# A change to a kernel

A Trainium2 kernel in raw Bass. Each change is traced through the code before it is run; then its result is given, and at the end why.

## The inputs

From the reference program:

~~~python
D_MODEL = 1024
BATCH = 1
SEQ = 256
DEPTH = 1
PLE_DIM = 256
EPS = 1e-6
RET_HEADS = 4
RET_DK = 128
RET_DV = 128
RET_CHUNK = 128
SWA_HEADS = 8
SWA_KV_HEADS = 2
SWA_GROUP = SWA_HEADS // SWA_KV_HEADS
SWA_HD = 64
WINDOW = 128
N_GROUPS = 4
EXPERTS_PER_GROUP = 8
N_EXPERTS = N_GROUPS * EXPERTS_PER_GROUP
EXPERT_FF = 256
TOP_K = 2
RET_QK = RET_HEADS * RET_DK
RET_V = RET_HEADS * RET_DV
SWA_Q = SWA_HEADS * SWA_HD
SWA_KV = SWA_KV_HEADS * SWA_HD
IN_SPLITS = (RET_QK, RET_QK, RET_V, RET_V, SWA_Q, SWA_KV, SWA_KV, D_MODEL, D_MODEL)
IN_WIDTH = sum(IN_SPLITS)
DEPTH_2 = 2
CTX_LEN = 256
GRID_W = 64
N_BRANCHES = 3
NA_HEADS = 8
NA_HEAD_DIM = 64
NA_WIDTH = NA_HEADS * NA_HEAD_DIM
NA_WIN_H = 8
NA_WIN_W = 16
GM_GROUPS = 4
GM_CHUNK = 128
GM_GROUP_DIM = 128
GM_WIDTH = GM_GROUPS * GM_GROUP_DIM
MLA_HEADS = 8
MLA_Q_RANK = 256
MLA_KV_RANK = 128
MLA_NOPE = 64
MLA_ROPE = 32
MLA_V = 64
MLA_QK = MLA_NOPE + MLA_ROPE
ROPE_AXIS_PAIRS = MLA_ROPE // 4
ROPE_THETA = 10000.0
def setup_inputs(seed=0):
    out = dict(first_inputs(seed))
    for name, value in second_inputs(seed + 1).items():
        if name != "x":
            out[name + "_2"] = value
    return out
def setup_inputs(seed=0):
    import zlib
    import numpy as np
    out = dict(_drawn_inputs(seed))
    spreads = {}
    factors = {'ret_gn_g': 3.67,
     'q_norm_g': 4.237,
     'k_norm_g': 4.325,
     'b_router_group': 3.081,
     'b_router_expert': 2.678,
     'ple_gate_norm_g': 8.0,
     'ple_norm_g': 6.32,
     'ctx_2': 3.168,
     'g_norm1_2': 8.0,
     'g_norm2_2': 5.313,
     'na_q_gain_2': 8.0,
     'na_k_gain_2': 8.0,
     'na_rpb_2': 43.308,
     'gm_ln_g_2': 8.0,
     'gm_ln_b_2': 8.0,
     'gm_b_s_2': 8.0,
     'mla_cq_gain_2': 8.0,
     'mla_ckv_gain_2': 8.0,
     'mla_w_uq_2': 2.936,
     'mla_q_gain_2': 8.0,
     'mla_k_gain_2': 8.0,
     'attn_sinks': 8.0}
    for name, (base, spread) in spreads.items():
        noise = np.random.default_rng([zlib.crc32(name.encode()), seed]).standard_normal(out[name].shape)
        drawn = base * np.exp(spread * noise) if base else spread * noise
        out[name] = jnp.asarray(drawn.astype(out[name].dtype))
    for name, factor in factors.items():
        out[name] = (out[name] * factor).astype(out[name].dtype)
    return out
~~~

## The kernel

This version passes the check below. Parts that the changes do not touch are left out, as marked.

~~~python
from contextlib import ExitStack
import numpy as np
import concourse.bass as bass
from concourse import mybir
F32 = mybir.dt.float32
F32R = mybir.dt.float32r
ALU = mybir.AluOpType
ACT = mybir.ActivationFunctionType
AX = mybir.AxisListType
P = 128
D = 1024
KD = D // P
S = 256
ST = S // P
# ... lines 15 to 18 left out
N_GROUPS, PER_GROUP, FF = 4, 8, 256
N_EXP = N_GROUPS * PER_GROUP
FT = FF // P
# ... lines 22 to 24 left out
MLA_H, MLA_QK, MLA_NOPE, MLA_ROPE, MLA_V = 8, 96, 64, 32, 64
# ... lines 26 to 40 left out
LC_G, LC_B, LC_WS, LC_BS, N_LC = 0, 512, 1024, 1536, 2048
RING = 3
SLOT = 2048
CHUNK = 1024
BUFS = 3
# ... lines 46 to 52 left out
MOD_TILES = 6 * KD
MOD_LATE = 14
MOD_EARLY = 2 * KD
# ... lines 56 to 69 stand in the diff
        self.block_at = {}
        self.block_end = {}
        self.tiles = []
# ... lines 73 to 158 left out
def norms_behind(l, name):
    first, n = {"q": (0, 4), "cq": (4, 2), "u": (6, 4 if l == 0 else 2)}[name]
# ... lines 161 to 165 left out
    at = lambda name, n=512: w[:, C1[name]:C1[name] + n]
# ... lines 167 to 198 left out
        at = lambda name, n=512: w[:, C2[name]:C2[name] + n]
# ... lines 200 to 238 left out
def program(nc, t, out):
    plan = make_plan(t)
    ctx = ExitStack()
    with ctx:
        def sb(name, shape, dtype=F32):
            return ctx.enter_context(nc.sbuf_tensor(name, shape, dtype))
        def views(name, shape, name_r, shape_r):
            place = ExitStack()
            whole = place.enter_context(nc.sbuf_tensor(name, shape, F32))
            place.close()
            return whole, sb(name_r, shape_r, F32R)
# ... lines 250 to 257 stand in the diff
        SQ = sb("SQ", [P, 2, 512])
        SCR, CR = views("SCR", [P, BUFS * 2 * CHUNK], "CR", [P, BUFS, 2, CHUNK])
        R = sb("R", [P, 2, 512])
        TMP = sb("TMP", [P, 2, 512])
        CST = sb("CST", [P, 3, P])
        VEC = sb("VEC", [P, N_VEC])
        LC = sb("LC", [P, N_LC])
        ROPE = sb("ROPE", [P, 2 * S + 2 * MLA_QK])
# ... lines 266 to 268 left out
        JUNK = sb("JUNK", [P, D])
        IDS = sb("IDS", [P, GROUPS_O], mybir.dt.int32)
# ... lines 271 to 290 left out
        PIN = cut(13568, 2, S)
# ... lines 292 to 302 left out
        SC = cut(14336, 2, D)
        ROWS = SQ[:, :, :].rearrange("p a (b n) -> p (a b) n", b=2)
        K0 = RET_H * 384 + SWA_H * 2 * P
        UPPER, SLOTS, LOCAL = BR[:, K0:K0 + P], BR[:, K0 + P:K0 + P + ROUNDS], BR[:, K0 + P + ROUNDS:K0 + P + ROUNDS + 1]
# ... lines 307 to 317 left out
        RX, at = {}, 0
        for name, n in (("logits", 36 * ST), ("equal", 8 * ST), ("best", ST), ("gmax", ST), ("m1", ST), ("m2", ST),
                        ("dist", ST), ("ratio", ST), ("gw", ST), ("s", ST), ("group", N_GROUPS * ST),
                        ("gsub", N_GROUPS * ST), ("gexp", N_GROUPS * ST), ("e8", 8 * ST), ("rest", 8 * ST),
                        ("first", 8 * ST), ("second", 8 * ST), ("in_group", 32 * ST)):
            RX[name] = TMP[:, 1, at:at + n]
            at += n
        PAST = RT[:, 608:608 + 32 * ENOUGH].rearrange("p (j e) -> p j e", j=ENOUGH)
        VALS, WSLOT = SM[:, 296:304].rearrange("p (v t) -> p v t", v=4), SM[:, 304:306]
# ... lines 327 to 332 stand in the diff
        PL = cut(0, KD, S)
        PLSQ = cut(2048, KD, S)
        loaded_in = sem("loaded_in")
# ... lines 336 to 351 left out
                                                 sem("probs_ready"))
        pt_ready, pt_copied, o_ready, o_stored = (sem("pt_ready"), sem("pt_copied"), sem("o_ready"),
# ... lines 354 to 361 stand in the diff
        masks_ready, ranks_ready, rows_ready, rows_copied, ids_ready = (
            sem("masks_ready"), sem("ranks_ready"), sem("rows_ready"), sem("rows_copied"), sem("overflow_ids_ready"))
        h_turned, h_copied = sem("h_turned"), sem("h_copied")
        gather_ready, gathered, slots_copied = sem("gather_ready"), sem("gathered"), sem("slots_copied")
# ... lines 366 to 378 left out
        mw_landed = [sem(f"w_mod_landed{i}") for i in range(2)]
# ... lines 380 to 383 left out
        def lens(l):
            T = 2 * S if l == 0 else S
            return dict(
# ... lines 387 to 389 left out
                MK=BR[:, :].rearrange("p (h n) -> p h n", h=MLA_H),
# ... lines 391 to 406 left out
        def chunk_views(i):
            b, k0, kn, c0, cn = plan.chunks[i]
            _, _, kt, cols = plan.blocks[b]
            src = ring[:, b % RING, 0:kt * cols].rearrange("p (k n) -> p k n", k=kt)[:, k0:k0 + kn, c0:c0 + cn]
            return [src] + [CR[:, i % BUFS, p, 0:kn * cn].rearrange("p (k n) -> p k n", k=kn) for p in range(2)]
# ... lines 412 to 429 stand in the diff
                eng.wait_ge(y_ready, 2 * b + 2)
            else:
# ... lines 432 to 440 stand in the diff
        def gathered_bank(g, dp):
            return PS[:, (3, 0, 1, 2)[dp], :] if g == 0 else XG
# ... lines 443 to 501 left out
        def _(sp):
            for dst, src in ((X[:, :, 0:S], t["xT"].rearrange("(k p) n -> p k n", p=P)),
                             (VEC[:, :], t["vec"]), (CST[:, :, :], t["cst"])):
                sp.dma_start(dst, src).then_inc(loaded_x, 16)
            def wait_used(n):
                kind, count = plan.block_end[plan.blocks[n][0]]
                sp.wait_ge(tile_ready if kind == "tile" else lo_done, count)
            def load_block(n, fresh=False):
                name, src, kt, cols = plan.blocks[n]
                if n >= RING and not fresh:
                    wait_used(n - RING)
                sp.dma_start(ring[:, n % RING, 0:kt * cols].rearrange("p (k n) -> p k n", k=kt),
                             src.rearrange("(k p) n -> p k n", p=P)).then_inc(landed[n % RING], 16)
            for n in range(RING):
# ... lines 516 to 523 stand in the diff
            after_router = plan.tile_at["router1"] + 1
            def load_expert_chunk(n):
                r, c = divmod(n, EXP_CHUNKS)
# ... lines 527 to 529 left out
                elif n < NW:
                    sp.wait_ge(tile_ready, after_router)
                    if n >= 4:
                        sp.wait_ge(h_turned, 2 * ST * (n - 3))
# ... lines 534 to 540 stand in the diff
            n0 = plan.n_before_moe
            for n in range(n0, plan.block_at["w_B0gv0"]):
                if n < n0 + RING:
                    wait_expert_used(sp, EXPERT_CHUNKS - NW + min(n % RING, 1))
                load_block(n, fresh=n < n0 + RING)
            sp.wait_ge(x_ready, 2 * KD)
            sp.dma_start(BR[:, :], t["na_bias"][0]).then_inc(bias_loaded, 16)
            for n in range(plan.block_at["w_B0gv0"], len(plan.blocks)):
                load_block(n)
            for k in range(0, KD, 2):
                sp.wait_ge(x_ready, X_UPDATES - KD + k + 2)
                sp.dma_start(out[k * P:k * P + 2 * P].rearrange("(k p) n -> p k n", p=P), X[:, k:k + 2, 0:S]
                             ).then_inc(stored, 16)
            sp.wait_ge(stored, 16 * KD // 2)
        @block.gpsimd
        def _(gp):
            def load_mod(l, n):
# ... lines 558 to 591 stand in the diff
                gp.dma_start(SCM[st], t["c_rows"][:, st * D:st * D + D]).then_inc(c_between, 16)
            gp.wait_ge(tile_ready, plan.tile_at["B0mix3"] + 1)
            for n in range(MOD_EARLY, MOD_TILES):
                load_mod(0, n)
            gp.wait_ge(tile_ready, plan.tile_at["B0out7"] + 1)
            gp.dma_start(BR[:, 2 * D:4 * D], t["c_rows"]).then_inc(c_again, 16)
            gp.wait_ge(mod_used, MOD_TILES)
            gp.dma_start(LC[:, :], t["lc"][1]).then_inc(lc_loaded, 16)
            for n in range(MOD_TILES):
                load_mod(1, n)
            gp.wait_ge(mod_used, 2 * MOD_TILES)
            gp.dma_start(BR[:, :], t["na_bias"][1]).then_inc(bias1_loaded, 16)
        @block.tensor
        def _(pe):
# ... lines 606 to 640 left out
            def fm3(tile, T, x=None):
                bank = open_tile(tile)
                W = split_weights()
# ... lines 644 to 649 left out
            def fm3_first(tiles, T):
                banks = [open_tile(tile) for tile in tiles]
                W = [split_weights() for _ in tiles]
# ... lines 653 to 659 left out
            def tm3(name, n, cols):
                banks = [open_tile(f"{name}{j}") for j in range(n)]
                for q in range(4):
                    W = split_weights()
# ... lines 664 to 673 left out
            def tm3_small(name, n, cols, bias=None):
                W = split_weights()
# ... lines 676 to 761 left out
            def merge(L, n, T):
                for b in range(n):
                    yh, yl = branch_parts(b, T)
                    for hf in range(2):
                        for j in range(4):
                            fm3(f"{L}gate{b}{hf}{j}", T)
                        for j in range(4):
                            bank = open_tile(f"{L}o{b}{hf}{j}")
                            if j % 2 == 0:
                                W = split_weights()
# ... lines 772 to 800 left out
                fm3(f"rk{j}", S)
            tm3("rv", ST, 512)
# ... lines 803 to 809 stand in the diff
                pe.matmul(bank[:, S:S + P], RK[:, hd, P:S], RQ[:, hd, P:S], start=True, stop=True
                          ).then_inc(tile_ready, 1)
# ... lines 812 to 836 left out
            W = split_weights()
# ... lines 838 to 847 left out
            for i in range(4 * ST):
                if i >= 2 * ST:
                    pe.wait_ge(h_copied, i - 2 * ST + 1)
                j, half = i // 2 % ST, i % 2
# ... lines 852 to 855 left out
                mm.then_inc(h_turned, 1)
# ... lines 857 to 866 left out
            def gather(g, dp):
# ... lines 868 to 880 left out
                mm.then_inc(gathered, 1)
            def gate_up(b):
                if b:
                    pe.wait_ge(hid_copied, b)
                for q in range(4):
# ... lines 886 to 898 stand in the diff
                for v in range(2):
                    for i in range(4):
# ... lines 901 to 904 left out
            def turn_hidden(b):
                pe.wait_ge(hid_done, b + 1)
                for f in range(FT):
                    mm = pe.transpose(GU[:, f * P:f * P + P], HID[:, b % 2, f * P:f * P + P], IDENT)
                mm.then_inc(hid_turned, 1)
            def down(b, half):
                if half == 0:
# ... lines 912 to 914 left out
                if b:
                    pe.wait_ge(y_lo, 2 * b - 1 + half)
                for f in range(FT):
# ... lines 918 to 930 stand in the diff
                pe.wait_ge(y_lo, 2 * b + 2)
                pe.wait_ge(scatter_ready, b + 1)
# ... lines 933 to 939 left out
            for b in range(ROUNDS):
# ... lines 941 to 954 left out
            W = weights("ple")
# ... lines 956 to 966 left out
            for l in range(2):
# ... lines 968 to 1021 left out
                for i in range(2 * MLA_H):
# ... lines 1023 to 1031 left out
                    src = b["MQ"][0:MLA_QK, i, 0:S] if i < MLA_H else b["MK"][0:MLA_QK, i - MLA_H, 0:S]
                    pe.matmul(bank[0:MLA_QK, 0:S], ROT, src, start=True, stop=True).then_inc(tile_ready, 1)
# ... lines 1034 to 1065 left out
        def _(act):
# ... lines 1067 to 1073 left out
            def step(ins):
                c["step"] += 1
                ins.then_inc(act_step, 1)
                act.wait_ge(act_step, c["step"])
            def split(name):
                while c["chunk"] < plan.split_by[plan.tile_at[name]]:
# ... lines 1080 to 1086 left out
                    src, hi, _ = chunk_views(i)
                    act.activation(hi, src, ACT.Copy).then_inc(hi_done, 1)
# ... lines 1089 to 1099 left out
            def norm_square(k, src, sq, x_tiles=None):
# ... lines 1101 to 1104 left out
                act.activation(sq(k), src(k), ACT.Square).then_inc(squares, 1)
# ... lines 1106 to 1110 left out
            def norm_high(T, shift=None, where=NS):
                for k in range(KD):
                    for st in range(T // S):
# ... lines 1114 to 1116 left out
                        if shift is None:
                            act.activation(HH[:, k, at], where[:, k, at], ACT.Copy).then_inc(norm_hi, 1)
# ... lines 1119 to 1121 left out
            def evacuate(name, dst, func=ACT.Copy, M=P, T=512):
                act.activation(dst, bank(name)[0:M, 0:T], func).then_inc(freed["act"], 1)
# ... lines 1124 to 1158 left out
            def merge(L, ys, Y, T):
# ... lines 1160 to 1164 left out
                for b in range(n):
                    for hf in range(2):
                        if L == "B0" and b == 0 and hf:
                            act.wait_ge(c_between, 32)
                            for st in range(2):
                                act.activation(SCM[st], SCM[st], ACT.Silu).then_inc(silu_between, 1)
# ... lines 1171 to 1187 left out
            norm("n_mix", KD, lambda k: X[:, k, 0:S], lambda k: NS[:, k, 0:S], S, 1.0 / D)
            norm_high(S)
            for j in range(4):
                evacuate(f"sq{j}", QK[:, j, :], T=S)
            for j in range(SWA_KV):
# ... lines 1193 to 1199 stand in the diff
            qk = QK.rearrange("p j n -> p (j n)")
            for j in range(4):
# ... lines 1202 to 1234 left out
            def turned(i):
                act.wait_ge(h_turned, i + 1)
# ... lines 1237 to 1250 left out
            def copy_slots(g, dp):
                act.wait_ge(gathered, 4 * g + dp + 1)
                act.activation(XS[:, g % 2, 2 * dp:2 * dp + 2, :].rearrange("p d n -> p (d n)"), gathered_bank(g, dp),
                               ACT.Copy).then_inc(slots_copied, 1)
            def y_high(b, half):
                act.wait_ge(y_ready, 2 * b + half + 1)
                act.activation(YHI[:, half * 512:half * 512 + 512], YB[half], ACT.Copy).then_inc(y_hi, 1)
            for dp in range(4):
                copy_slots(0, dp)
            for b in range(ROUNDS):
                nxt = b // 2 + 1
                wait_expert_used(act, EXP_CHUNKS * b + 3)
# ... lines 1263 to 1268 left out
                if 2 * nxt < ROUNDS:
                    copy_slots(nxt, 2 * (b % 2))
                y_high(b, 0)
                if 2 * nxt < ROUNDS:
                    copy_slots(nxt, 2 * (b % 2) + 1)
                y_high(b, 1)
            wait_expert_used(act, EXPERT_CHUNKS - 1)
            for j in range(8):
# ... lines 1277 to 1282 stand in the diff
            for j in range(8):
                if j == 2:
# ... lines 1285 to 1291 left out
                if j >= 2:
                    norm_square(j - 2, lambda k: X[:, k, :], lambda k: NS[:, k, :], lambda k: f"pleg{k}")
            for l in range(2):
# ... lines 1295 to 1333 left out
                act.activation(rs, rs, ACT.Exp, scale=-0.5).then_inc(gv_rstd, 1)
# ... lines 1335 to 1370 left out
                if l == 0:
                    act.wait_ge(c_again, 16)
                    act.activation(SC2, SC2, ACT.Silu).then_inc(silu_again, 1)
# ... lines 1374 to 1395 left out
        def _(dve):
# ... lines 1397 to 1404 left out
            def step(ins):
                c["step"] += 1
                ins.then_inc(dve_step, 1)
                dve.wait_ge(dve_step, c["step"])
            def split(name):
                while c["chunk"] < plan.split_by[plan.tile_at[name]]:
                    c["chunk"] += 1
                    dve.wait_ge(hi_done, c["chunk"])
                    src, hi, lo = chunk_views(c["chunk"] - 1)
                    dve.tensor_tensor(lo, src, hi, ALU.subtract).then_inc(lo_done, 1)
# ... lines 1415 to 1431 left out
            def norm(n, src, dst, T, gain, r=0):
                wait_rstd()
                for k in range(n):
                    dve.scalar_tensor_tensor(out=dst(k), in0=src(k), scalar=gain(k), in1=R[:, r, 0:T],
                                             op0=ALU.mult, op1=ALU.mult).then_inc(normed, 1)
                c["normed"] += n
            def norm_split(T, gain, shift=None, where=NS):
                wait_rstd()
                parts = [(st, k) for k in range(KD) for st in range(T // S)]
                def scale(st, k):
                    at = slice(st * S, st * S + S)
                    dve.scalar_tensor_tensor(out=where[:, k, at], in0=X[:, k, at], scalar=gain(st, k), in1=R[:, 0, at],
                                             op0=ALU.mult, op1=ALU.mult).then_inc(scaled, 1)
# ... lines 1445 to 1464 left out
            def attention(units):
                u0 = c["unit"]
                c["unit"] += len(units)
                def maxima(u):
# ... lines 1469 to 1472 left out
                    if x["sink"] is None:
                        dve.tensor_reduce(nm, s, AX.X, ALU.max, negate=True).then_inc(negmax, 1)
                        return
                    step(dve.tensor_reduce(m, s, AX.X, ALU.max))
                    dve.tensor_scalar(nm, m, x["sink"], -1.0, ALU.max, ALU.mult).then_inc(negmax, 1)
# ... lines 1478 to 1497 left out
            def merge(L, ys, Y, T):
# ... lines 1499 to 1504 left out
                for b in range(n):
# ... lines 1506 to 1515 left out
                    for hf in range(2):
# ... lines 1517 to 1521 left out
                        for j in range(4):
# ... lines 1523 to 1527 left out
                            dst = y if b == 0 else TMP[:, j % 2, 0:T]
                            dve.tensor_tensor(dst, SG[:, j, 0:T], ps, ALU.mult).then_inc(freed["dve"], 1)
# ... lines 1530 to 1544 left out
            def route():
# ... lines 1546 to 1572 left out
                first, second = tiles("first", PER_GROUP), tiles("second", PER_GROUP)
# ... lines 1574 to 1583 left out
                dve.tensor_tensor(BOTH, PICK[:, 0], PICK[:, 1], ALU.add).then_inc(masks_ready, 1)
# ... lines 1585 to 1593 left out
            def places():
# ... lines 1595 to 1611 left out
                def twice(x):
                    return x.rearrange("p (o e) -> p o e", o=1).broadcast_to([P, ST, N_EXP])
                step(dve.scalar_tensor_tensor(out=POS, in0=rank, scalar=LANE - 0.5, in1=twice(GAP), op0=ALU.is_gt,
                                              op1=ALU.mult))
                step(dve.tensor_tensor(PLACE, rank, twice(BASE), ALU.add))
                step(dve.tensor_tensor(POS, POS, PLACE, ALU.add))
                pos = POS.rearrange("p t (o e) -> p o t e", o=1).broadcast_to([P, 2, ST, N_EXP])
                step(dve.tensor_tensor(CHOSEN, PICK, pos, ALU.mult))
                step(dve.tensor_reduce(VALS[:, 0:2, :], CHOSEN, AX.X, ALU.add))
            def overflow_ids(upto):
                ends = upto.rearrange("p (o e) -> p o e", o=1).broadcast_to([P, GROUPS_O, N_EXP])
# ... lines 1623 to 1629 stand in the diff
                if g >= 2:
                    dve.wait_ge(gathered, 4 * (g - 2) + 4)
                for j in range(ST):
                    step(dve.tensor_scalar(TG, IOTA[:, g, :], VALS[:, 0, j:j + 1], None, ALU.is_equal))
                    ins = dve.scalar_tensor_tensor(out=GAT[:, g % 2, j, :], in0=IOTA[:, g, :], scalar=VALS[:, 1, j:j + 1],
                                                   in1=TG, op0=ALU.is_equal, op1=ALU.add)
# ... lines 1636 to 1638 left out
            def scatter_matrix(b):
# ... lines 1640 to 1650 left out
                dve.scalar_tensor_tensor(out=SCA[:, b % 2, :], in0=ROWS[:, 1, :], scalar=at, in1=TW[:, 1, :],
                                         op0=ALU.is_equal, op1=ALU.add).then_inc(scatter_ready, 1)
            steps = [[(n, st) for n in range(MOD_TILES) for st in range(2 if l == 0 or n < 2 * KD else 1)]
                     for l in range(2)]
            def modulate_next(l):
                if c["mod"][l] == len(steps[l]):
                    return
                n, st = steps[l][c["mod"][l]]
                early = l == 0 and n < MOD_EARLY
                c["mod"][l] += 1
                done = sum(c["mod"])
                if st == 0 and n == 0:
                    dve.wait_ge((silu_c, silu_again)[l], 1)
                if l == 0 and st == 0 and n == MOD_EARLY:
                    dve.wait_ge(silu_between, 2)
                if done > 1:
# ... lines 1667 to 1674 stand in the diff
                    dve.nop().then_inc(mod_used, 1)
            def modulation_bias(l, n0, n1):
                b0 = VEC_AT["bmod"][0] + MOD_TILES * l
                for st in range(2):
                    last = n1 if l == 0 or st == 0 else min(n1, 2 * KD)
                    if n0 < last:
                        step(dve.tensor_tensor(MOD[:, l, n0:last, st], MOD[:, l, n0:last, st],
                                               VEC[:, b0 + n0:b0 + last], ALU.add))
            dve.wait_ge(loaded_x, 48)
            for name, dim in (("qn_g", SWA_D), ("naq_0", NA_D), ("naq_1", NA_D), ("mq_0", MLA_QK), ("mq_1", MLA_QK)):
                step(dve.tensor_scalar(vec(name), vec(name), dim ** -0.5, None, ALU.mult))
            split("n_mix")
            norm_split(S, lambda st, k: vec("mix_g", k))
            for j in range(4):
# ... lines 1689 to 1694 left out
            for i in range(3):
# ... lines 1696 to 1698 left out
                dve.scalar_tensor_tensor(out=x, in0=x, scalar=vec("qn_g" if i < 2 else "kn_g"), in1=R[:, 1 - i % 2, :],
                                         op0=ALU.mult, op1=ALU.mult).then_inc(hn_done, 1)
            c["hn"] = 3
            for name in four("rq") + four("rk") + ["rv0", "rv1"] + four("rg"):
# ... lines 1703 to 1709 stand in the diff
                if hd >= 2:
                    dve.wait_ge(tile_ready, plan.tile_at[f"ret_y{hd - 2}"] + 1)
                dve.tensor_tensor(RSM[:, hd % 2, :], BRET[:, hd, :], ps[:, 0:384], ALU.mult).then_inc(masked, 1)
# ... lines 1713 to 1715 left out
            for j in range(2):
                name = f"ret_mean{j}"
                at = slice(j * 512, j * 512 + 512)
                dve.scalar_tensor_tensor(out=yr[:, at], in0=bank(name), scalar=-1.0 / RET_D, in1=yr[:, at],
                                         op0=ALU.mult, op1=ALU.add).then_inc(freed["dve"], 1)
# ... lines 1721 to 1727 left out
            for hd in range(RET_H):
# ... lines 1729 to 1731 left out
                dve.scalar_tensor_tensor(out=YR[:, hd, :], in0=YR[:, hd, :], scalar=vec("ret_b", hd),
                                         in1=RG[:, hd, :], op0=ALU.add, op1=ALU.mult).then_inc(ret_done, 1)
            YA = BR[:, 0:KD * S].rearrange("p (k n) -> p k n", k=KD)
            merge("A", [YR, YS], YA, S)
            for j in range(KD):
                name = f"Aout{j}"
                dve.tensor_tensor(X[:, j, 0:S], X[:, j, 0:S], bank(name)[:, 0:S], ALU.add).then_inc(freed["dve"], 1)
# ... lines 1739 to 1755 left out
            def y_rest(b, half):
                dve.wait_ge(y_hi, 2 * b + half + 1)
                at = slice(half * 512, half * 512 + 512)
                dve.tensor_tensor(YLO[:, at], YB[half], YHI[:, at], ALU.subtract).then_inc(y_lo, 1)
            for b in range(ROUNDS):
                dve.wait_ge(silu_done, b + 1)
                dve.scalar_tensor_tensor(out=HID[:, b % 2, :], in0=HID[:, b % 2, :], scalar=WSLOT[:, b % 2:b % 2 + 1],
                                         in1=GU[:, S:2 * S], op0=ALU.mult, op1=ALU.mult).then_inc(hid_done, 1)
# ... lines 1764 to 1771 left out
            dve.wait_ge(scattered, ROUNDS)
            for d in range(KD):
                dve.tensor_tensor(X[:, d, 0:S], X[:, d, 0:S], acc(d), ALU.add).then_inc(x_ready, 1)
# ... lines 1775 to 1781 left out
            for j in range(KD):
                split(f"pleg{j}")
                dve.wait_ge(freed["act"], plan.freed[f"pleg{j}"][1])
                dve.tensor_tensor(TMP[:, j % 2, 0:S], SG[:, j % 4, 0:S], PL[:, j, :], ALU.mult).then_inc(gate_used, 1)
                dve.wait_ge(gate_used, j + 1)
                dve.tensor_tensor(X[:, j, 0:S], X[:, j, 0:S], TMP[:, j % 2, 0:S], ALU.add).then_inc(x_ready, 1)
# ... lines 1788 to 1793 left out
            def gains(l, n):
                g, tile = ((f"g1_{l}", 8), (f"g2_{l}", 32))[n]
                at = VEC_AT[g][0]
                for s in range(2 if n == 0 or l == 0 else 1):
                    step(dve.scalar_tensor_tensor(out=MA[:, n, s, :], in0=MOD[:, l, tile:tile + KD, s], scalar=1.0,
                                                  in1=VEC[:, at:at + KD], op0=ALU.add, op1=ALU.mult))
            assert c["mod"][0] == 2 * MOD_EARLY
# ... lines 1801 to 1806 stand in the diff
                def residual(name, j, tile, last=True):
                    for s in range(T // S):
                        at = slice(s * S, s * S + S)
                        ins = dve.scalar_tensor_tensor(out=X[:, j, at], in0=bank(name)[:, at],
                                                       scalar=MOD[:, l, tile + j, s:s + 1], in1=X[:, j, at],
                                                       op0=ALU.mult, op1=ALU.add)
# ... lines 1813 to 1872 left out
                for q_ in range(T // P):
                    u = b["U"][:, :, q_ * P:q_ * P + P]
                    ps = bank(f"{L}mix{q_}").rearrange("p (g n) -> p g n", g=GM_G)
                    dve.tensor_tensor(u, u, ps, ALU.mult).then_inc(freed["dve"], 1)
# ... lines 1877 to 1881 left out
                def scale(i):
# ... lines 1883 to 1889 left out
                    else:
                        dve.scalar_tensor_tensor(out=head(i), in0=bank(name)[0:MLA_QK, :], scalar=gain, in1=KRG,
                                                 op0=ALU.mult, op1=ALU.add).then_inc(freed["dve"], 1)
                def rotate(i):
# ... lines 1894 to 1897 left out
                    dve.tensor_tensor(tmp, SIN, bank(name)[0:MLA_QK, 0:S], ALU.mult).then_inc(freed["dve"], 1)
# ... lines 1899 to 1902 left out
                    dve.tensor_tensor(x[:, 0:Ti], x[:, 0:Ti], R[0:MLA_QK, i % 2, 0:Ti], ALU.mult).then_inc(ml_done, 1)
                dve.wait_ge(rope_key, l + 1)
                dve.tensor_scalar(KRG, KRB, vec(f"mk_{l}")[0:MLA_QK], None, ALU.mult).then_inc(rope_key_scaled, 1)
# ... lines 1906 to 1929 left out
                def up(g):
# ... lines 1931 to 1935 left out
                    for j in range(GT):
# ... lines 1937 to 1942 left out
                        dve.tensor_tensor(SQ[:, j % 2, 0:T], relu, relu, ALU.mult).then_inc(hid_sq, 1)
# ... lines 1944 to 1963 left out
                if l == 0:
                    dve.wait_ge(mod_step, sum(c["mod"]))
# ... lines 1966 to 1971 left out
def constants():
# ... lines 1973 to 1982 left out
    ret = np.concatenate([ret, ret[:, :, 0:P]], axis=2).reshape(P, -1)
    rel = j[:, None] + P - np.arange(2 * P)[None, :]
    slopes = np.exp2(-8.0 * np.arange(1, SWA_H + 1) / SWA_H)
    swa = np.where(((rel >= 0) & (rel < P))[:, None, :], -slopes[None, :, None] * rel[:, None, :], NEG)
# ... lines 1987 to 1993 stand in the diff
             rows(LANE * np.arange(1, ENOUGH + 1) + 0.5, P)]
    iota = rows(slots.T.reshape(-1), P).astype(f)
    mask1 = np.concatenate([ret, swa.reshape(P, -1), upper] + table, axis=1).astype(f)
    tok = np.arange(S)
    freqs = (f(10000.0) ** (-np.arange(8, dtype=f) / f(8))).astype(f)
    rope = np.zeros((P, 2 * S + 2 * MLA_QK), f)
    rope[:, 0:S] = 1.0
    for axis, place in enumerate((tok // GRID_W, tok % GRID_W)):
        ang = place.astype(f)[None, :] * freqs[:, None]
        for half in range(2):
# ... lines 2004 to 2020 left out
def layout(i):
    f = np.float32
    i = {k: np.asarray(v) for k, v in i.items()}
    cst, mask1, iota, rope = constants()
# ... lines 2025 to 2037 left out
    vec.append(cols(i["b_mod_2"].reshape(-1)))
    ukv = i["mla_w_ukv_2"].reshape(2, P, MLA_H, MLA_NOPE + MLA_V)
    nope = np.concatenate([ukv[..., :MLA_NOPE], np.zeros((2, P, MLA_H, MLA_ROPE), f)], axis=3)
    ukv = np.concatenate([nope.reshape(2, P, -1), ukv[..., MLA_NOPE:].reshape(2, P, -1)], axis=2)
    lc = np.stack([np.concatenate([rows(i["gm_ln_g_2"][l], P), rows(i["gm_ln_b_2"][l], P),
                                   i["gm_w_s_2"][l].transpose(2, 0, 1).reshape(P, -1),
                                   rows(i["gm_b_s_2"][l], P)], axis=1) for l in range(2)])
# ... lines 2045 to 2050 stand in the diff
        w_in=i["w_in"][0],
        w_sk=np.concatenate([i["w_in"][0][:, C1["sk"] + 64 * (j // 2):C1["sk"] + 64 * (j // 2) + 64]
                             for j in range(4)], axis=1), w_ret_o=i["w_ret_o"][0], w_swa_o=i["w_swa_o"][0], w_out=i["w_out"][0],
        w_r=np.concatenate([i["w_router_group"][0], i["w_router_expert"][0]], axis=1),
        b_r=np.concatenate([i["b_router_group"][0], i["b_router_expert"][0]])[None],
        w_exp=w_exp, w_ple=i["w_ple"][0],
        w_ple_gate=i["w_ple_gate"][0],
        w_mod=i["w_mod_2"].transpose(0, 2, 1).reshape(2 * MOD_TILES, P, D),
# ... lines 2059 to 2073 left out
~~~

## The check

Each version is built for the chip and then run in the instruction-level simulator with its race detector on. The run must end, and the outputs must be finite and agree with the reference within bounds. A version can fail by a data race, a semaphore race, a deadlock, NaN or inf, wrong values, a read of memory that it has not written, or a refusal by the build. The simulator fills memory that was never written with NaN and refuses most reads of bytes that still belong to an earlier tile.

## Change 1, to the kernel above

~~~diff
--- before.py
+++ after.py
@@ -56,14 +56,17 @@
 LANE = 32
 LANES = P // LANE
 ROUNDS = 12
-FULL = 8
+TWO = (2, 5, 8, 11)
 GROUPS_O = 16
 ENOUGH = (S - 1) // LANE
 EXP_CHUNKS = 6
 NW = EXP_CHUNKS
 OW = 3
 def experts_of(r):
-    return list(range(3 * r, 3 * r + 3)) if r < FULL else list(range(FULL + 2 * r, FULL + 2 * r + 2))
+    first = 3 * r - sum(x < r for x in TWO)
+    return list(range(first, first + 2 + (r not in TWO)))
+def overflow_of(r):
+    return [ROUNDS + TWO.index(r), r] if r in TWO else [r]
 class Plan:
     def __init__(self):
         self.blocks = []
@@ -250,8 +253,8 @@
         def sem(name):
             return ctx.enter_context(nc.semaphore(name))
         X = sb("X", [P, KD, 2 * S])
-        HHF, HH = views("HHF", [P, 2 * SLOT], "HH", [P, KD, 2 * S])
-        HLF, HL = views("HLF", [P, 2 * SLOT], "HL", [P, KD, 2 * S])
+        HXW, HX = views("HXW", [P, 4 * SLOT], "HX", [P, 2, KD, 2 * S])
+        HHF, HLF, HH, HL = HXW[:, 0:2 * SLOT], HXW[:, 2 * SLOT:4 * SLOT], HX[:, 0, :, :], HX[:, 1, :, :]
         ring = sb("ring", [P, RING, SLOT])
         A, AR = views("A", [P, 16384], "AR", [P, 16384])
         BR = sb("BR", [P, 4096])
@@ -327,6 +330,7 @@
         BELOW = TMP[:, 1, :].rearrange("p (j e) -> p j e", j=GROUPS_O)
         COUNT = RT[:, 1008:1008 + GROUPS_O]
         MW = LC[:, :].rearrange("p (b n) -> p b n", b=2)
+        MW0 = [X[:, 4 * b:4 * b + 4, S:2 * S] for b in range(2)]
         MW2 = BR[:, 0:2 * D].rearrange("p (b n) -> p b n", b=2)
         SC2 = BR[:, 2 * D:4 * D].rearrange("p (s n) -> p s n", s=2)
         SCM = [x[:, :, :].rearrange("p a n -> p (a n)") for x in (SQ, R)]
@@ -354,8 +358,9 @@
                                                   sem("o_stored"))
         branch_hi, branch_split = sem("branch_high"), sem("branch_split")
         merged, merged_hi, merged_split = sem("merged"), sem("merged_high"), sem("merged_split")
-        over_landed = [sem(f"overflow_chunk_landed{i}") for i in range(OW)]
-        more_landed = [sem(f"more_overflow_landed{i}") for i in range(NW)]
+        over_landed = [sem(f"overflow_pair_landed{i}") for i in range(OW)]
+        more_landed = [sem(f"more_overflow_landed{i}") for i in range(NW // 2)]
+        loaded_ctx = sem("loaded_ctx")
         iota_loaded = sem("iota_loaded")
         moe_landed = [sem(f"expert_chunk_landed{i}") for i in range(NW)]
         moe_used = sem("expert_chunk_used")
@@ -412,18 +417,18 @@
         EXPERT_CHUNKS = EXP_CHUNKS * ROUNDS
         def expert_slot(n):
             c = n % NW
-            whole = (ring[:, :, :].rearrange("p a n -> p (a n)") if c < 2 else SCR[:, :] if c < 4 else
-                     HHF[:, :] if c == 4 else HLF[:, :])
-            at = 3 * CHUNK * (c % 2 if c < 4 else 0)
-            return whole[:, at:at + 3 * CHUNK].rearrange("p (e n) -> p e n", e=3)
-        def over_slot(n):
-            s = n % OW
-            if s < 2:
-                return BR[:, s * CHUNK:s * CHUNK + CHUNK]
-            return TMP[:, :, :].rearrange("p a n -> p (a n)")
-        def lane_weights(n):
-            W = expert_slot(n)
-            return [W[:, 0, :], W[:, 1, :], W[:, 2, :], over_slot(n)]
+            at = 3 * CHUNK * (c % 2)
+            return base_pair(n // 2)[:, at:at + 3 * CHUNK].rearrange("p (e n) -> p e n", e=3)
+        def base_pair(m):
+            return (ring[:, :, :].rearrange("p a n -> p (a n)"), SCR[:, :], HXW[:, 0:6 * CHUNK])[m % (NW // 2)]
+        def over_pair(m):
+            return (BR[:, 0:2 * CHUNK], LC[:, :], HXW[:, 6 * CHUNK:8 * CHUNK])[m % OW]
+        def base_lanes(n):
+            return slice(0, 3) if n // EXP_CHUNKS not in TWO else slice(1, 3) if n % 2 else slice(0, 2)
+        def lane_weights(n, at):
+            W, O = expert_slot(n), over_pair(n // 2)[:, n % 2 * CHUNK + at:n % 2 * CHUNK + at + 512]
+            order = (1, 2, 0) if n // EXP_CHUNKS in TWO and n % 2 else (0, 1, 2)
+            return [W[:, e, at:at + 512] for e in order] + [O]
         def wait_expert_used(eng, n):
             b, c = divmod(n, EXP_CHUNKS)
             if c == EXP_CHUNKS - 1:
@@ -432,9 +437,11 @@
                 eng.wait_ge(moe_used, (EXP_CHUNKS - 1) * b + c + 1)
         def wait_landed(eng, n):
             eng.wait_ge(moe_landed[n % NW], 16 * (n // NW + 1))
-            eng.wait_ge(over_landed[n % OW], 16 * (n // OW + 1))
-            if n // EXP_CHUNKS >= FULL:
-                eng.wait_ge(more_landed[n % NW], 16 * (n // NW - FULL + 1))
+            r, m = n // EXP_CHUNKS, n // 2
+            if n % 2 == 0:
+                eng.wait_ge(over_landed[m % OW], 16 * (m // OW + 1))
+                if r in TWO:
+                    eng.wait_ge(more_landed[m % (NW // 2)], 16 * (TWO.index(r) + 1))
         def acc(d):
             return PS[:, 4 + d // 2, (d % 2) * S:(d % 2) * S + S]
         GU, XG, YB = PS[:, 0, :], PS[:, 1, :], [PS[:, 2, :], PS[:, 3, :]]
@@ -516,8 +523,7 @@
                 load_block(n)
             for dst, src in ((BR[:, 0:t["mask1"].shape[1]], t["mask1"]), (SM[0:1, 256:256 + 36], t["b_r"]),
                              (A[:, 14336:14336 + 2 * D], t["c_rows"]),
-                             (X[:, :, S:2 * S], t["ctxT"].rearrange("(k p) n -> p k n", p=P)),
-                             (ROPE[:, :], t["rope"]), (PIN, t["pT"].rearrange("(k p) n -> p k n", p=P))):
+                                                          (ROPE[:, :], t["rope"]), (PIN, t["pT"].rearrange("(k p) n -> p k n", p=P))):
                 sp.dma_start(dst, src).then_inc(loaded_in, 16)
             for n in range(RING, plan.n_before_moe):
                 load_block(n)
@@ -534,7 +540,8 @@
                 else:
                     wait_expert_used(sp, n - NW)
                 e = experts_of(r)
-                sp.dma_start(expert_slot(n)[:, 0:len(e), :], t["w_exp"][e[0]:e[-1] + 1, c].rearrange("e p n -> p e n")
+                sp.dma_start(expert_slot(n)[:, base_lanes(n), :],
+                             t["w_exp"][e[0]:e[-1] + 1, c // 2, :, c % 2].rearrange("e p n -> p e n")
                              ).then_inc(moe_landed[n % NW], 16)
             for n in range(EXPERT_CHUNKS):
                 load_expert_chunk(n)
@@ -558,34 +565,40 @@
                 i = MOD_TILES * l + n
                 if n >= 2 and (l, n - 2) not in ((0, MOD_EARLY - 2), (0, MOD_EARLY - 1)):
                     gp.wait_ge(mod_used, i - 1)
-                gp.dma_start((MW, MW2)[l][:, n % 2, :], t["w_mod"][i]).then_inc(mw_landed[n % 2], 16)
-            rows_of = t["w_exp"].rearrange("e c p n -> (e c p) n")
-            def load_overflow(n, j, dst, landed_at):
+                early = l == 0 and n < MOD_EARLY
+                dst = MW0[n % 2] if early else (MW, MW2)[l][:, n % 2, :]
+                src = t["w_mod"][i].rearrange("p (k n) -> p k n", n=S) if early else t["w_mod"][i]
+                gp.dma_start(dst, src).then_inc(mw_landed[n % 2], 16)
+            rows_of = t["w_exp"].rearrange("e c p h n -> (e c p) (h n)")
+            def load_overflow(m, j, dst, landed_at):
                 gp.indirect_dma_start(
                     out=dst, out_offset=None, in_=rows_of,
                     in_offset=bass.IndirectOffsetOnAxis(ap=IDS[:, j:j + 1], axis=0),
-                    element_offset=(n % EXP_CHUNKS) * P * CHUNK,
-                    bounds_check=(N_EXP - 1) * EXP_CHUNKS * P + P - 1, oob_is_err=False).then_inc(landed_at, 16)
+                    element_offset=(m % (EXP_CHUNKS // 2)) * P * 2 * CHUNK,
+                    bounds_check=(N_EXP - 1) * EXP_CHUNKS // 2 * P + P - 1, oob_is_err=False).then_inc(landed_at, 16)
             def overflow():
                 gp.wait_ge(ids_ready, 1)
-                for n in range(EXPERT_CHUNKS):
-                    if n == 6 * EXP_CHUNKS:
-                        for m in range(MOD_LATE, MOD_EARLY):
-                            load_mod(0, m)
-                    r = n // EXP_CHUNKS
-                    if n == OW - 1:
-                        gp.wait_ge(gathered, 4)
-                    if n >= OW:
-                        wait_expert_used(gp, n - OW)
-                    load_overflow(n, r, over_slot(n), over_landed[n % OW])
-                    if r >= FULL:
-                        wait_expert_used(gp, n - NW)
-                        load_overflow(n, r + ROUNDS - FULL, expert_slot(n)[:, 2, :], more_landed[n % NW])
+                for m in range(EXPERT_CHUNKS // 2):
+                    if 2 * m == 6 * EXP_CHUNKS:
+                        for n in range(MOD_LATE, MOD_EARLY):
+                            load_mod(0, n)
+                    r = 2 * m // EXP_CHUNKS
+                    groups = overflow_of(r)
+                    if m == OW - 1:
+                        gp.wait_ge(h_turned, 4 * ST)
+                    if m >= OW:
+                        wait_expert_used(gp, 2 * (m - OW) + 1)
+                    load_overflow(m, groups[-1], over_pair(m), over_landed[m % OW])
+                    if r in TWO:
+                        load_overflow(m, groups[0], base_pair(m)[:, 2 * CHUNK:4 * CHUNK],
+                                      more_landed[m % (NW // 2)])
             gp.wait_ge(tile_ready, plan.tile_at["sq3"] + 1)
             for n in range(MOD_LATE):
                 load_mod(0, n)
             overflow()
+            wait_expert_used(gp, EXPERT_CHUNKS - 1)
             gp.wait_ge(mod_used, MOD_EARLY)
+            gp.dma_start(X[:, :, S:2 * S], t["ctxT"].rearrange("(k p) n -> p k n", p=P)).then_inc(loaded_ctx, 16)
             gp.dma_start(LC[:, :], t["lc"][0]).then_inc(lc_loaded, 16)
             gp.wait_ge(ml_done, 2 * MLA_H)
             for st in range(2):
@@ -803,7 +816,7 @@
             for j in range(4):
                 fm3(f"rg{j}", S)
             next_phase()
-            pe.wait_ge(loaded_in, 16 * 6)
+            pe.wait_ge(loaded_in, 16 * 5)
             def ret_scores(hd):
                 bank = open_tile(f"ret_s{hd}")
                 pe.matmul(bank[:, 0:S], RK[:, hd, 0:P], RQ[:, hd, :], start=True, stop=True)
@@ -886,13 +899,13 @@
                     pe.wait_ge(slots_copied, 4 * (b // 2) + max(q + 1, 2))
                     n = EXP_CHUNKS * b + q
                     wait_landed(pe, n)
-                    W = lane_weights(n)
                     for kk in range(2):
                         k = 2 * q + kk
+                        W = lane_weights(n, kk * 512)
                         for h in range(LANES):
                             at = (b % 2) * P + h * LANE
                             mm = pe.matmul(GU[h * LANE:h * LANE + LANE, :], XS[:, (b // 2) % 2, k, at:at + LANE],
-                                           W[h][:, kk * 512:kk * 512 + 512], start=(k == 0), stop=(k == KD - 1),
+                                           W[h], start=(k == 0), stop=(k == KD - 1),
                                            tile_position=(0, h * LANE))
                     mm.then_inc(moe_used, 1)
             def token_rows():
@@ -918,13 +931,13 @@
                     n = EXP_CHUNKS * b + 4 + f
                     if half == 0:
                         wait_landed(pe, n)
-                    W = lane_weights(n)
+                    W = lane_weights(n, half * 512)
                     if half and f == FT - 1:
                         mm.then_inc(moe_used, 1)
                     for h in range(LANES):
                         mm = pe.matmul(YB[half][h * LANE:h * LANE + LANE, :],
                                        HIDT[:, b % 2, f * P + h * LANE:f * P + h * LANE + LANE],
-                                       W[h][:, half * 512:half * 512 + 512], start=(f == 0), stop=(f == FT - 1),
+                                       W[h], start=(f == 0), stop=(f == FT - 1),
                                        tile_position=(0, h * LANE))
                 mm.then_inc(y_ready, 1)
             def scatter(b):
@@ -1193,7 +1206,7 @@
                 evacuate(f"sk{j}", QK[:, 4 + j, :], T=S)
             for j in range(ST):
                 evacuate(f"sv{j}", SV[:, j, :], T=P)
-            act.wait_ge(loaded_in, 16 * 6)
+            act.wait_ge(loaded_in, 16 * 5)
             act.activation(SC, SC, ACT.Silu).then_inc(silu_c, 1)
             ln_exp()
             act.wait_ge(freed["act"], plan.freed[f"sk{SWA_KV - 1}"][1])
@@ -1277,6 +1290,7 @@
                 evacuate(f"ple{j}", PL[:, j, :], T=S)
             norm("n_pleg", KD, lambda k: X[:, k, 0:S], lambda k: NS[:, k, 0:S], S, 1.0 / D, lambda k: "ple7")
             norm_high(S)
+            act.wait_ge(loaded_ctx, 16)
             act.wait_ge(freed["act"], plan.freed["ple7"][1])
             for k in range(KD):
                 act.activation(PLSQ[:, k, :], PL[:, k, :], ACT.Square).then_inc(squares, 1)
@@ -1623,7 +1637,7 @@
                 nth = NTH.rearrange("p (j o) -> p j o", o=1).broadcast_to([P, GROUPS_O, N_EXP])
                 step(dve.tensor_tensor(BELOW, ends, nth, ALU.is_le))
                 step(dve.tensor_reduce(COUNT, BELOW, AX.X, ALU.add))
-                dve.tensor_scalar(IDS[:, :], COUNT, float(EXP_CHUNKS * P), LOCAL, ALU.mult, ALU.add).then_inc(ids_ready, 1)
+                dve.tensor_scalar(IDS[:, :], COUNT, float(EXP_CHUNKS // 2 * P), LOCAL, ALU.mult, ALU.add).then_inc(ids_ready, 1)
             def gather_matrix(g):
                 if g:
                     dve.wait_ge(gather_ready, g)
@@ -1667,8 +1681,10 @@
                     dve.wait_ge(mod_step, done - 1)
                 if st == 0:
                     dve.wait_ge(mw_landed[n % 2], 16 * (MOD_TILES // 2 * l + n // 2 + 1))
-                dve.tensor_tensor_reduce(out=JUNK[:, :], in0=(MW, MW2)[l][:, n % 2, :], in1=SC2[:, st, :] if l else SC[:, st, :] if early else SCM[st], scale=1.0,
-                                         scalar=0.0, op0=ALU.mult, op1=ALU.add,
+                w, x, out = (MW, MW2)[l][:, n % 2, :], SC2[:, st, :] if l else SCM[st], JUNK[:, :]
+                if early:
+                    w, x, out = MW0[n % 2], *(a.rearrange("p (k n) -> p k n", n=S) for a in (SC[:, st, :], out))
+                dve.tensor_tensor_reduce(out=out, in0=w, in1=x, scale=1.0, scalar=0.0, op0=ALU.mult, op1=ALU.add,
                                          accum_out=MOD[:, l, n, st:st + 1]).then_inc(mod_step, 1)
                 if c["mod"][l] == len(steps[l]) or steps[l][c["mod"][l]][0] > n:
                     dve.wait_ge(mod_step, done)
@@ -1703,7 +1719,7 @@
                 split(name)
                 modulate_next(0)
             next_phase()
-            dve.wait_ge(loaded_in, 16 * 6)
+            dve.wait_ge(loaded_in, 16 * 5)
             for hd in range(RET_H):
                 name = f"ret_s{hd}"
                 ps = bank(name)
@@ -1801,6 +1817,7 @@
             dve.wait_ge(mod_step, c["mod"][0])
             modulation_bias(0, 0, 2 * KD)
             gains(0, 0)
+            dve.wait_ge(loaded_ctx, 16)
             for l in range(2):
                 L, b = f"B{l}", lens(l)
                 T = b["T"]
@@ -1987,7 +2004,7 @@
     upper = j[:, None] < j[None, :]
     slots = np.zeros((P, ROUNDS))
     for r in range(ROUNDS):
-        groups = experts_of(r) + [N_EXP + r + ROUNDS - FULL] * (r >= FULL) + [N_EXP + r]
+        groups = experts_of(r) + [N_EXP + j for j in overflow_of(r)]
         slots[:, r] = (LANE * np.array(groups)[:, None] + np.arange(LANE)[None, :]).reshape(P)
     e = LANE * np.arange(N_EXP)
     table = [slots, j[:, None], rows(e, P), rows(LANE * N_EXP - LANE - e, P), rows(np.arange(GROUPS_O), P),
@@ -2045,6 +2062,7 @@
     gate_up = np.concatenate([i["w_exp_gate"][0], i["w_exp_up"][0]], axis=2).reshape(N_EXP, 4, 2, P, 2 * FF)
     gate_up = gate_up.transpose(0, 1, 3, 2, 4).reshape(N_EXP, 4, P, 4 * FF)
     w_exp = np.concatenate([gate_up, i["w_exp_down"][0].reshape(N_EXP, FT, P, D)], axis=1)
+    w_exp = w_exp.reshape(N_EXP, EXP_CHUNKS // 2, 2, P, CHUNK).transpose(0, 1, 3, 2, 4)
     return dict(
         xT=i["x"][0].T, ctxT=i["ctx_2"][0].T, pT=i["p"][0, 0].T, vec=np.concatenate(vec, axis=1), cst=cst,
         rope=rope, mask1=mask1, iota=iota, lc=lc, na_bias=np.stack([window_bias(i["na_rpb_2"][l]) for l in range(2)]),
~~~

### Trace

1. The diff in order.
   - Constants: `FULL` goes. `TWO`, a new `experts_of` and `overflow_of` arrive.
   - `HXW`/`HX` replace two pairs of views, and HH, HL, HHF, HLF become slices.
   - `MW0` lies in X[:, :, S:2S].
   - Semaphores: `over_landed` counts pairs, `more_landed` has 3, and `loaded_ctx` is new.
   - Slots: `base_pair`, `over_pair` (BR, LC, HXW tail), `base_lanes`, `lane_weights`, `wait_landed`.
   - SP: the ctx load goes, and the expert source has a new layout.
   - GpSimd: the early mod destination is MW0, overflow goes by pairs, and ctx loads after the experts.
   - PE: `loaded_in` 16*5 and the W arguments.
   - ACT and DVE: 16*5 and `loaded_ctx`. DVE also gets the id factor and a 3-D reduce.
   - Host: the slots table and the `w_exp` transpose.

2. Expert assignment. r=0 gives 0,1,2. r=2 has first=6 and gives 6,7. r=3 has first 9-1=8 and gives 8,9,10. r=5 gives 14,15. r=8 has first 24-2=22 and gives 22,23. r=11 has first 33-3=30 and gives 30,31. All 32 are covered once. Overflow groups are 0..11 plus 12..15, which is 16 = `GROUPS_O`. The slots table always has four groups a round.

3. Does lane order match the table? For r=2 the table is experts 6, 7, group 12, group 2. An even chunk has SP filling e=0,1 (floats 0..2047), and the gather to `base_pair(m)[:, 2048:4096]` puts its h=0 half at 2048..3071, which is e=2. An odd chunk starts at 3072: lanes 1:3 are 4096..6143, and the h=1 half at 3072..4095 is e=0. Order (1,2,0) gives 6, 7, group 12, then O from `groups[-1]` = group 2. It matches.

4. Source layout. `w_exp` becomes [32, 3, P, 2, 1024]. SP reads `[e, c // 2, :, c % 2]`, which is the old chunk c. `rows_of` has rows (e*3+c)*128+p of width 2048. Ids are COUNT*384+LOCAL, the offset is (m%3)*128*2048, and the bound is 31*6//2*128+127 = 12031, the last row of c=0 of expert 31. Widths 2048 match BR[:, 0:2048], LC (N_LC = 2048) and HXW[:, 6144:8192].

5. Slot sizes. ring is 3*2048 = 6144, SCR 3*2*1024 = 6144 and HXW 8192. The third pair uses 0:6144 and its overflow 6144:8192, with no overlap. Total SBUF is unchanged. HX is [P,2,8,512] = 8192 over HXW, and slices replace tensors with the same [P, 8, 512] shape.

6. Reuse within the loop. Overflow pair m≥3 waits for chunk 2(m-3)+1, the second chunk of the pair in the same slot, since both cycles are 3. Trip m=3 waits for chunk 1; m=6 (round 2) for chunk 7, which also frees `base_pair(6)`; m=35 for chunk 65. The gathers read HBM and write only freed bytes. SP's chunk 18 (round 3) writes ring 0..3071 after chunk 12 is used, and that use read the gathered 2048..3071. Chunk 19 covers 3072..6143 after chunk 13. Closed.

7. Landing counts. `over_landed[m%3]` reaches 16*(m//3+1), where m//3 is the round. `more_landed` gets one DMA per TWO round and is waited as 16, 32, 48, 64. Each slot's next DMA waits for the previous pair's use, so increments on one semaphore are not in flight together. Odd chunks skip the waits. Gate q=1,3 follow q=0,2 on the PE, and down f=1 follows f=0 at half 0, so one wait covers both halves.

8. First entry to the HX area. SP n=4 writes 0..3071, inside the former HHF range, after h_turned ≥ 4. n=5 writes 3072..6143 across HH and HL after h_turned ≥ 8, all 4*ST = 8 groups of transposes. Overflow m=2 writes 6144..8191 after 4*ST = 8. The router ran earlier, since `ids_ready` follows routing. The TMP slot is gone, so dropping the `gathered` wait leaves nothing exposed.

9. MW0. Tiles n and n+2 share X[:, 4b:4b+4, S:2S], and load n waits mod_used ≥ n-1, as before. Nothing loads ctx there now, and the visible phase A accesses to X use 0:S. The nop on `mod_used` follows `dve.wait_ge(mod_step, done)`, so DVE has finished reading. The reduce views are all [P, 4, 256] and run over the same flat order; fp32 SBUF operands are legal on VectorE.

10. ctx. GpSimd loads it after chunk 71 is used and mod_used ≥ 16. The consumer `norm_square` over X[:, k, :] sits after ACT's `loaded_ctx` wait, and DVE waits before `for l`. Could this cycle? ACT stops before the PLSQ squares until DVE has reduced tiles 14 and 15. Those calls are in left-out lines; their load stands at pair 18, in round 6, which fits use in the rounds. No printed line shows a cycle.

11. Counts of `loaded_in`: mask1, b_r, c_rows, rope and pT are 5 DMAs, and all three waits printed say 16*5.

12. After the experts. ring slot 0 waits for chunk 66, slots 1 and 2 for chunk 67. In round 11 chunk 66 reads 0..3071 and chunk 67 reads 3072..6143, which covers them. The LC reload waits for chunk 71. BR reload waits for x_ready, after `scattered`. HH and SCR rewrites follow ACT's wait for chunk 71.

13. Out-of-range gathers. When only j or fewer overflow groups exist, COUNT is 32, the id is past the bound and nothing is written (`oob_is_err=False`); stale bytes are then multiplied by zero rows. BR, HXW, ring and SCR hold finite data. LC does not: earlier the early mod tiles filled it, and now its first printed writer is overflow m=1. Is LC unwritten when the PE reads it? Round 0 uses group 0, which is real when any one expert takes more than LANE = 32 of 512 choices (mean 16). Then every partition of LC is written in round 0, and later skips leave finite data. With grouped routing and biases scaled by about 3, one crowded expert is likely, though no printed line proves it.

14. Whether IOTA or another buffer lies in LC is in left-out lines; the base kernel also wrote LC there up to tile 13 and again in round 6, so no printed access conflicts.

15. Forecast. Layouts, counts and slot reuse agree. The riskiest new access is the PE's read of LC as overflow pair 1, closed by the round-0 gather of group 0 with the `over_landed[1]` wait, provided one overflow group exists. The likelier outcome is a pass, with an unwritten read or NaN as the alternative.

Verdict before the run: it passes the check (chance of passing: 73 in 100).

### Result

The version produced NaN or inf.

~~~text
NonfiniteError: LC has 65536 nan elements, 100%
~~~

## Trying a fix

Step 13 found it: 65536 is 128 × 512, one PE lane operand from `over_pair(1)`, and 100% means group 0's gather wrote no row of LC. The HXW tail likely shares the slip in HL's unused columns, so both need finite bytes before their first gathers.

~~~diff
--- before.py
+++ after.py
@@ -362,4 +362,5 @@
         more_landed = [sem(f"more_overflow_landed{i}") for i in range(NW // 2)]
         loaded_ctx = sem("loaded_ctx")
+        over_cleared = sem("overflow_cleared")
         iota_loaded = sem("iota_loaded")
         moe_landed = [sem(f"expert_chunk_landed{i}") for i in range(NW)]
@@ -579,4 +580,6 @@
             def overflow():
                 gp.wait_ge(ids_ready, 1)
+                gp.memset(LC[:, :], 0.0).then_inc(over_cleared, 1)
+                gp.wait_ge(over_cleared, 1)
                 for m in range(EXPERT_CHUNKS // 2):
                     if 2 * m == 6 * EXP_CHUNKS:
@@ -587,4 +590,6 @@
                     if m == OW - 1:
                         gp.wait_ge(h_turned, 4 * ST)
+                        gp.memset(over_pair(m), 0.0).then_inc(over_cleared, 1)
+                        gp.wait_ge(over_cleared, 2)
                     if m >= OW:
                         wait_expert_used(gp, 2 * (m - OW) + 1)
~~~

Both clears finish before the gathers that follow them, and the PE's `over_landed` waits order its reads behind both, so skipped rows read as zero. The clears sit where the gathers already wrote, adding one semaphore and no space. The remaining risk is a fault behind the NaN, in left-out readers of HL or in the moved ctx load; a pass is the likelier outcome. Chance of passing: 77 in 100.

The patched version passed the check.

The run confirms that the clears end the NaN and that no second fault shows; it was not run on a chip. The patch cures the fault and keeps the whole change. What it adds is order: GpSimd finishes clearing LC before it issues gather 0, and the tail before gather 2. The `over_pair(m)` clear rests on "likely" unused HL columns in left-out code, and neither clear was tested alone. The try's "skipped rows read as zero" holds for the two cleared slots only until a real group has been gathered there; after that a skipped row reads that group's finite weights, which the zero columns of an empty lane cancel.

## Why change 1 failed

The deciding rule is in the gather's own arguments. With no overflow group, COUNT is 32 and each id is 32·384 + p ≥ 12288, above the bound 12031. `oob_is_err=False` then skips every row, yet `over_landed[1]` is still met. Empty lanes have zero XS columns, but zero times NaN is NaN.

Before the change `over_slot` was BR and TMP, never LC, and the early mod tiles filled LC through `MW`.

On a chip, leftover SBUF bytes might be finite or NaN patterns, so harm there is unclear.

The trace in hindsight. Step 13 reached the mechanism, then waved it through: "one crowded expert is likely, though no printed line proves it". The mean load it computed, 16 against LANE = 32, does not show that any expert overflows. Correctness had come to depend on an input statistic.

Its words "BR, HXW, ring and SCR hold finite data" were also unchecked. `HXW[:, 6144:8192]` is HL for k = 4 to 7, with rows of 2S = 512. The printed uses before the experts have T = S, such as `norm_split(S, ...)`, and fill only columns 0:S. The other half had no printed writer, so a skipped pair 2 would likely have exposed NaN as well (not run; left-out lines could hold a writer). The patched version clears it.

Step 15 repeated the condition "provided one overflow group exists" and still forecast a pass. Step 13 had itself noted that "earlier the early mod tiles filled it", so the missing write was seen and only its weight misjudged.

To carry over. When a gather that may skip out-of-range rows is pointed at a new buffer, find a writer of finite data for every byte that is later read from that buffer, for the case in which all rows are skipped, and check whether the same change moved an older writer away.
